# A change to a kernel

A Trainium2 kernel in raw Bass. Each change is traced through the code before it is run; then its result is given, and at the end why.

## The inputs

From the reference program:

~~~python
D_MODEL = 1024
BATCH = 1
SEQ = 256
DEPTH = 2
HEAD_DIM = 64
N_HEADS = D_MODEL // HEAD_DIM
D_FF = 4 * D_MODEL
DECAY_LORA = 64
AAA_LORA = 64
GATE_LORA = 160
N_SHIFT_MIX = 6
BLOCK_Q = 128
N_A_LAYERS = DEPTH // 2
N_B_LAYERS = DEPTH - N_A_LAYERS
NORM_EPS = 1e-6
GN_EPS = 64e-5
N_MIXERS = 2
NEG = -1e30
D_FF_2 = 4 * D_MODEL
RET_HEADS = 4
RET_DK = D_MODEL // RET_HEADS
RET_DV = 2 * RET_DK
RET_CHUNK = 128
RET_THETA = 10000.0
RET_IN = 2 * RET_HEADS * RET_DK + 2 * RET_HEADS * RET_DV
MOBA_HEADS = 8
MOBA_DH = D_MODEL // MOBA_HEADS
MOBA_BLOCK = 256
MOBA_TOPK = 3
MOBA_QCHUNK = 8
ROPE_THETA = 500000.0
ROPE_DIM = MOBA_DH // 4
MOBA_IN = 3 * MOBA_HEADS * MOBA_DH
_drawn_inputs = setup_inputs
def setup_inputs(seed=0):
    out = dict(first_inputs(seed))
    for name, value in second_inputs(seed + 1).items():
        if name != "x":
            out[name + "_2"] = value
    return out
def setup_inputs(seed=0):
    import zlib
    import numpy as np
    out = dict(_drawn_inputs(seed))
    spreads = {}
    factors = {'rwkv_w1': 8.0,
     'rwkv_w2': 8.0,
     'rwkv_a0': 2.977,
     'rwkv_a1': 3.052,
     'rwkv_a2': 3.171,
     'rwkv_k_k': 4.025,
     'rwkv_lnx_w': 2.787,
     'rwkv_lnx_b': 5.155,
     'kv_norm_g': 2.99,
     'k_norm_g': 5.84,
     'attn_norm_g': 5.918,
     'q_norm_g': 6.089,
     'ln_mlp_post_1_2': 2.787,
     'ln_mix_post_1_2': 2.904}
    for name, (base, spread) in spreads.items():
        noise = np.random.default_rng([zlib.crc32(name.encode()), seed]).standard_normal(out[name].shape)
        drawn = base * np.exp(spread * noise) if base else spread * noise
        out[name] = __import__('jax').numpy.asarray(drawn.astype(out[name].dtype))
    for name, factor in factors.items():
        out[name] = (out[name] * factor).astype(out[name].dtype)
    return out
~~~

## The kernel

This version passes the check below. Parts that the changes do not touch are left out, as marked.

~~~python
from contextlib import ExitStack
import numpy as np
import concourse.bass as bass
from concourse import mybir
F32 = mybir.dt.float32
F32R = mybir.dt.float32r
ACT = mybir.ActivationFunctionType
ALU = mybir.AluOpType
AXX = mybir.AxisListType.X
P = 128
D = 1024
T = 256
FF = 4096
MT = T // P
KT = D // P
RAW_RING, SPLIT_RING = 4, 2
UK, UN = 4, 512
NH = 16
HD = 64
# ... lines 20 to 123 left out
def build(nc, a, out):
    with ExitStack() as ctx:
        def sb(name, shape, dt=F32):
            return ctx.enter_context(nc.sbuf_tensor(name, shape, dt))
        def sem(name):
            return ctx.enter_context(nc.semaphore(name))
# ... lines 130 to 145 left out
        psum = [ctx.enter_context(nc.psum_tensor(f"bank{i}", [P, 512], F32)) for i in range(8)]
        def at(off, *dims):
# ... lines 148 to 153 left out
            return v.rearrange(f"p ({' '.join(names)}) -> p {' '.join(names)}", **dict(zip(names, dims)))
# ... lines 155 to 182 left out
        rT, kT, V, G = at(14592, KT, T), at(16640, KT, T), at(18688, MT, D), at(20736, MT, D)
# ... lines 184 to 190 left out
        AR = at(4128, KT * 2, 2, P)
        BE = aT
        Y = at(0, MT, D)
        MB, X2, TI_, TT_ = (at(10496 + 1024 * i, 2, KT, HD) for i in range(4))
        PM = [at(1024, 2, KT, HD), at(8240, 2, KT, HD)]
        MBM = [[at(23296, 2, KT, HD), at(0, 2, KT, HD)], [at(1024, 2, KT, HD), at(9264, 2, KT, HD)]]
        M2 = [at(14592, 4, 3, P), raw[:, 2].rearrange("p k n -> p (k n)")[:, UN:4 * UN].rearrange(
# ... lines 198 to 202 left out
        SA = [at(22784 + 256 * l, 256) for l in range(2)]
        SR = [at(16128 + 256 * l, 256) for l in range(2)]
        S0 = at(23296, KT, P)
# ... lines 206 to 216 left out
        fO, fCAUSAL = at(22192, MT, D), at(7200, 384)
        rDEC, rCOS, rSIN = at(0, RET_H, T), at(1024, T), at(1280, T)
        rQ, rK = at(1536, RET_H, 2, T), at(7168, RET_H, 2, T)
        rV, rG = at(9216, MT, 2 * D), at(13312, MT, 2 * D)
        rA, rB = [at(17408 + 512 * i, 2, T) for i in range(2)], [at(18432 + 512 * i, 2, T) for i in range(2)]
        rPT = [at(o, 384) for o in (19456, 19840, 17408, 17792)]
        RET_BANK = [4, 6, 4, 6]
        POST = at(20224, 2, D)
        PTMP = at(22272, 2, MT, UN)
        mQ, mCOS, mSIN, mSWAP, mCAUSAL = at(0, KT, T), at(2048, T), at(2304, T), at(2560, ROPE), at(2592, 384)
        mTMP, mTMP2 = at(2976, 2, T), at(3488, 2, T)
        mK, mV = at(7168, KT, T), at(9216, MT, D)
        mRB = at(4000, T)
        mL, mE, mPT = at(11264, 2, 384), at(12032, 2, 384), at(12800, 2, 384)
        mO = at(13568, MT, D)
        raw_landed = [sem(f"raw_landed{i}") for i in range(RAW_RING)]
        hi_done, lo_done, unit_used = sem("hi_done"), sem("lo_done"), sem("unit_used")
        acc_read = {"act": sem("acc_read_act"), "dve": sem("acc_read_dve")}
        spread_in, odd_read = sem("spread_in"), sem("odd_read")
        x_in = [sem(f"x_in{i}") for i in range(4)]
        ident_in, const_in, vecs_in, lora_in = sem("ident_in"), sem("const_in"), sem("vecs_in"), sem("lora_in")
        lnrow_in, fox_in, ret_in, moba_in = sem("lnrow_in"), sem("fox_in"), sem("ret_in"), sem("moba_in")
        post_in, out_done = sem("post_in"), sem("out_done")
        ss_done, ms_done, sd_done, rstd_done, xn_ready = (sem(n) for n in (
            "ss_done", "ms_done", "sd_done", "rstd_done", "xn_ready"))
        xn_act = sem("xn_act")
        turned, turned_hi, turned_lo, hT_ready = sem("turned"), sem("turned_hi"), sem("turned_lo"), sem("hT_ready")
        residual, eps_ready = sem("residual"), sem("eps_ready")
        row_ready, half_done = sem("row_ready"), sem("half_done")
        first_columns = sem("first_columns")
        differences, rate_weighted = sem("differences"), sem("rate_weighted")
        pss_done, pms_done, psd_done, ptmp_done = (sem(n) for n in (
            "pss_done", "pms_done", "psd_done", "ptmp_done"))
        up_done, up_low, up_sum, square_done, h_hi, h_lo = (sem(n) for n in (
            "up_done", "up_low", "up_sum", "square_done", "h_hi", "h_lo"))
        dve_step, pool_step = sem("dve_step"), sem("pool_step")
        first_mixed, first_hi, first_lo, mixed, mix_hi, mix_lo, lora1, lora1_act, lora2, lora2_read = (sem(n) for n in (
            "first_mixed", "first_hi", "first_lo", "mixed", "mix_hi", "mix_lo", "lora1", "lora1_act", "lora2", "lora2_read"))
        lw_ready, centred, exps_ready, sq_ready, sums_ready, sums_ms, sums_sd, rn_ready, rn_spread, spread_read = (
            sem(n) for n in ("lw_ready", "centred", "exps_ready", "sq_ready", "sums_ready", "sums_ms", "sums_sd",
                             "rn_ready", "rn_spread", "spread_read"))
        bonus_prod, bonus_sum, bonus_read, prepared, rho_ready, scale_ready = (sem(n) for n in (
            "bonus_prod", "bonus_sum", "bonus_read", "prepared", "rho_ready", "scale_ready"))
        pair_prod, pair_masked, half_prod, half_ready, inv_prod, inv_doubled, step_prod, doubled = (sem(n) for n in (
            "pair_prod", "pair_masked", "half_prod", "half_ready", "inv_prod", "inv_doubled", "step_prod", "doubled"))
        first_masked, level_masked, bonus_copied, bonus_turned = (sem(n) for n in (
            "first_masked", "level_masked", "bonus_copied", "bonus_turned"))
        beta_prod, beta_ready, turn_prod, ti_ready, tt_ready, corner_prod, corner_ready, p1_prod, p1_ready, \
            t12_prod, t12_ready, t22_ready = (sem(n) for n in (
                "beta_prod", "beta_ready", "turn_prod", "ti_ready", "tt_ready", "corner_prod",
                "corner_ready", "p1_prod", "p1_ready", "t12_prod", "t12_ready", "t22_ready"))
        rhs_prod, rhs_ready, sa_prod, sa_ready, y_prod, y_ready, keys_turned, keys_ready, state_prod, \
            state_ready = (sem(n) for n in (
# ... lines 270 to 276 stand in the diff
            "wf_hi", "wf_lo", "f_prod", "f_z", "f_abs", "f_ln", "negc_ready", "zeroed", "bias_in"))
        logits, masked, maxed, expd, e_turned, pt_ready, av_prod, att_out = (sem(n) for n in (
            "logits", "masked", "maxed", "expd", "e_turned", "pt_ready", "av_prod", "att_out"))
        rope_swapped, rope_cos, roped = sem("rope_swapped"), sem("rope_cos"), sem("roped")
        rotated, scores, decayed, ret_prod, ret_ss, ret_ms, ret_sd, ret_out = (sem(n) for n in (
            "rotated", "scores", "decayed", "ret_prod", "ret_ss", "ret_ms", "ret_sd", "ret_out"))
        block = ctx.enter_context(nc.Block())
        def raw_full(u):
            return 16 * (u // RAW_RING + 1)
        @block.sync
        def _(sp):
            def load_unit(name, u, row):
                if u >= RAW_RING:
                    sp.wait_ge(lo_done, 2 * (u - RAW_RING + 1))
                sp.dma_start(raw[:, u % RAW_RING].rearrange("p k n -> p (k n)"), a["w_" + name][row])\
                    .then_inc(raw_landed[u % RAW_RING], 16)
            for q in range(4):
                m, f = q % 2, q // 2
                sp.dma_start(X[:, m, f * UN:(f + 1) * UN], a["x"][:, m, f * UN:(f + 1) * UN]).then_inc(x_in[q], 16)
            sp.dma_start(vecs[:, :, :].rearrange("p v k -> p (v k)"), a["vecs"]).then_inc(vecs_in, 16)
            sp.dma_start(ident[:, :], a["ident"]).then_inc(ident_in, 16)
            load_unit("k", 0, 0)
            load_unit("k", 1, 1)
            for n, dst in (("w1", w1s), ("a1", a1s)):
                sp.dma_start(dst.rearrange("p k n -> p (k n)"), a[n]).then_inc(lora_in, 16)
            load_unit("k", 2, 2)
            load_unit("k", 3, 3)
            sp.dma_start(g1s.rearrange("p k n -> p (k n)"), a["g1"]).then_inc(lora_in, 16)
            for n, dst in (("w2", w2s), ("a2", a2s)):
                for b in range(4):
                    cols, rows = slice(2 * b * P, 2 * (b + 1) * P), slice(b % 2 * LORA, (b % 2 + 1) * LORA)
                    sp.dma_start(dst[rows, cols], a[n][:, cols]).then_inc(lora_in, 16)
            sp.dma_start(g2a[:, :], a["g2a"]).then_inc(lora_in, 16)
            for b in range(4):
                cols = slice(b % 2 * UN, (b % 2 + 1) * UN)
                sp.dma_start(g2b[b * QUARTER:(b + 1) * QUARTER, cols], a["g2b"][:, cols]).then_inc(lora_in, 16)
            for n in CONST_KEEP[1:-1]:
                sp.dma_start(keep[n][:, :], a[n]).then_inc(const_in, 16)
            for name, kt, nn in GEMMS:
                if kt:
                    for i in range(nn * kt // UK):
                        u = U0[name] + i
                        if name == "rwo" and i == 2:
                            sp.wait_ge(y_prod, 8)
                        if name == "rwo" and i == 3:
                            sp.wait_ge(gate_ready, 4)
                        if u >= 4:
                            load_unit(name, u, (0, 2, 1, 3)[i] if name in BY_K else i)
                    continue
                for i in range(MLP_UNITS):
                    load_unit(name, U0[name] + i, i)
            for i in range(4):
                m, h = i // 2, i % 2
# ... lines 330 to 334 left out
        def _(act):
            done = [0]
            def hi_unit(u):
                act.wait_ge(raw_landed[u % RAW_RING], raw_full(u))
                for e in range(2):
                    ks = slice(e * UK // 2, (e + 1) * UK // 2)
# ... lines 341 to 360 left out
            def norm_first():
# ... lines 362 to 368 left out
                for f in range(2):
                    s = slice(f * UN, (f + 1) * UN)
# ... lines 371 to 538 left out
            read_chunk("v", 0, by_token_plain(V))
# ... lines 540 to 566 left out
            read_chunk("v", 1, by_token_plain(V))
# ... lines 568 to 601 left out
            for c in range(2):
                if c:
                    corner(1)
                else:
                    act.wait_ge(kappa_ready, 1)
                for i in range(5):
                    for f in range(2):
                        act.wait_ge(half_prod, 10 * c + 2 * i + f + 1)
                        act.activation(PM[c][:, f], psum[4 + f][:, :].rearrange("p (h s) -> p h s", h=KT), ACT.Copy)\
# ... lines 611 to 621 left out
                for f in range(2):
                    act.wait_ge(doubled, 10 * c + 8 + f + 1)
                    act.activation(PM[c][HD:P, f], TT_[HD:P, f], ACT.Copy).then_inc(t22_ready, 1)
                for f in range(2):
                    act.wait_ge(t12_prod, 2 * c + f + 1)
                    act.activation(PM[c][0:HD, f], psum[6 + f][0:HD, :].rearrange("p (h s) -> p h s", h=KT),
# ... lines 628 to 631 left out
                for g in range(4):
                    G_ = 4 * c + g
                    act.wait_ge(rhs_prod, G_ + 1)
                    act.activation(SR[g % 2], psum[4][:, 0:256], ACT.Copy, scale=-1.0).then_inc(rhs_ready, 1)
# ... lines 636 to 649 left out
                    act.activation(SA[g % 2], psum[4][:, 256:512], ACT.Copy).then_inc(sa_ready, 1)
# ... lines 651 to 787 left out
        def _(dve):
# ... lines 789 to 794 left out
            def lo_unit(u):
                for e in range(2):
                    ks = slice(e * UK // 2, (e + 1) * UK // 2)
# ... lines 798 to 825 left out
            def norm_first():
# ... lines 827 to 830 left out
                for f in range(2):
                    s = slice(f * UN, (f + 1) * UN)
# ... lines 833 to 900 left out
            def post_norm(i, ue, bank0, row):
# ... lines 902 to 917 left out
                for m in range(MT):
# ... lines 919 to 921 left out
                    if m and i < 3:
# ... lines 923 to 925 left out
                        for h, signal in enumerate((first_columns, residual)):
                            s = slice(h * T, (h + 1) * T)
# ... lines 928 to 945 left out
            def head_means(i, scale, eps):
                r, bank = (rn, 2) if i == 0 else (frn, 4)
                dve.wait_ge(sums_ready, i + 1)
                dve.tensor_scalar(r, psum[bank][:, 0:T], scale, eps, ALU.mult, ALU.add).then_inc(sums_ms, 1)
# ... lines 950 to 1002 left out
            def mix_to_lo(j, order, half):
                dve.wait_ge(mix_hi, j)
                s = slice(half * KT, (half + 1) * KT)
                dve.tensor_tensor(XL[:, s], XM[order % 2], XH[:, s].bitcast(F32), ALU.subtract).then_inc(mix_lo, 1)
            def first_to_lo(b):
                dve.wait_ge(first_hi, b + 1)
                s = slice(2 * b, 2 * b + 2)
                dve.tensor_tensor(XL[:, s], XM[0][:, s], XH[:, s].bitcast(F32), ALU.subtract).then_inc(first_lo, 1)
            for b in range(4):
                s = slice(2 * b, 2 * b + 2)
# ... lines 1013 to 1077 left out
            dve.tensor_tensor(AR[:, :, 0], kk16, E1[:, :, 0:P], ALU.mult).then_inc(prepared, 1)
# ... lines 1079 to 1091 left out
            def prepare(c):
# ... lines 1093 to 1099 left out
                for f in range(2):
                    dve.wait_ge(ti_ready, 2 * c + f + 1)
                    dve.transpose(TT_[:, f], TI_[:, f]).then_inc(tt_ready, 1)
            def level(c, i, work):
                for f in range(2):
                    n = 10 * c + 2 * i + f
                    rows = slice(0, P if i < 4 else HD)
                    dve.wait_ge(inv_prod, n + 1)
                    dve.tensor_tensor(TI_[rows, f], TI_[rows, f], bank8(6 + f)[rows], ALU.subtract).then_inc(inv_doubled, 1)
                    if i < 4:
                        dve.wait_ge(inv_doubled, n + 1)
                        dve.transpose(TT_[:, f], TI_[:, f]).then_inc(doubled, 1)
                    else:
                        dve.wait_ge(step_prod, 2 * c + f + 1)
                        dve.tensor_tensor(TT_[:, f], TT_[:, f], bank8(f), ALU.subtract).then_inc(doubled, 1)
                work(i)
            def pair_mask(c, g):
# ... lines 1117 to 1119 left out
                if c == 0 and g < 2:
                    dve.wait_ge(cleared, g + 1)
                for h in range(4):
                    dve.wait_ge(pair_prod, 4 * G_ + h + 1)
                    b = psum[h][:, 0:3 * P].rearrange("p (b t) -> p b t", b=3)
                    for rows, ts in ((slice(0, HD), slice(0, HD)), (slice(0, P), slice(HD, P))):
                        ins = dve.tensor_tensor(M2[g % 2][rows, h, :, ts], b[rows, :, ts], pm[rows, :, ts], ALU.mult)
                    ins.then_inc(pair_masked, 1)
            def state(g):
                dve.wait_ge(state_prod, g + 1)
                for pp in range(2):
                    p = 2 * g + pp
                    dve.scalar_tensor_tensor(S0[:, p], psum[7][:, pp * P:(pp + 1) * P], state_scale[:, p:p + 1],
                                             keep["head_blocks"][:, :], ALU.mult, ALU.mult).then_inc(state_ready, 1)
            def group_norm(r, part):
# ... lines 1135 to 1151 left out
                elif part == 4:
                    dve.wait_ge(gate_ready, r + 1)
                    step(dve.tensor_tensor(y2, y2, G[:, r // 2, (r % 2) * UN:(r % 2 + 1) * UN], ALU.mult))
                else:
                    v = W[:, (r % 2) * UN:(r % 2 + 1) * UN] if r >= 2 else V[:, 0, r * UN:(r + 1) * UN]
                    dve.tensor_tensor(y2, y2, v, ALU.add)\
                        .then_inc(y_done, 1)
            def first_work(i):
                for q in {0: (0,), 4: (1,)}.get(i, ()):
                    dve.wait_ge(acc_read["act"], READ_COUNT[CHUNK0["r"] + q][1])
                    s = slice(q * KT, (q + 1) * KT)
                    dve.tensor_tensor(AR[:, s, 1], r16[:, s], E1[:, s, 1:LW], ALU.mult).then_inc(rho_ready, 1)
                if i == 4:
                    dve.wait_ge(rho_ready, 2)
                    dve.wait_ge(kappa_ready, 1)
                    dve.wait_ge(lo_done, 2 * (U0["rwo"]))
                    for p in range(KT):
                        ins = dve.scalar_tensor_tensor(BONUS[:, p].rearrange("p (c t) -> p c t", c=2),
                                                       AR[:, 2 * p:2 * p + 2, 1], gain("r_k", p),
# ... lines 1171 to 1178 left out
            dve.wait_ge(kappa_ready, 1)
# ... lines 1180 to 1226 left out
            def normed_keys(b):
                dve.wait_ge(rn_spread, 4 + b + 1)
                for f in range(2):
                    s = slice(f * HD, (f + 1) * HD)
                    ins = dve.tensor_tensor(fKP[s, 2 * b + f:NH:8], bank_kt(4 + b)[s], fK[s, b:KT:4], ALU.mult)
                ins.then_inc(spread_read, 1)
            def normed_queries(f, b):
                dve.wait_ge(rn_spread, 8 + b + 1)
                s = slice(f * HD, (f + 1) * HD)
# ... lines 1236 to 1365 left out
            def rope(i, name, src, b):
                s = slice(2 * b, 2 * b + 2)
# ... lines 1368 to 1378 left out
                    read_scaled(name, src, n)
                lo_upto(U0[after] + 3)
                rope(i, name, src, 0)
                rope(i, name, src, 1)
                lo_upto(U0[after] + 4)
                rope(i, name, src, 2)
                rope(i, name, src, 3)
            lo_upto(U0["mo"] + 1)
            attention(NH, MOBA_H, MOBA_D ** -0.5, mL, mCAUSAL, MOBA_D, mO, "mo")
            post_norm(2, U0["mo"] + 4, 0, 0)
            turn_lo("mlp3", (0, 1))
            lo_upto(U0["mlp3"] + 2)
            turn_lo("mlp3", (2, 3))
            mlp(3, None)
            post_norm(3, U0["mlp3"] + MLP_UNITS, 2, 1)
        @block.gpsimd
        def _(pool):
            pool.wait_ge(const_in, 16 * (len(CONST_KEEP) - 2))
            pool.wait_ge(sums_ready, 1)
            pool.dma_start(SPREAD0.rearrange("p k f -> p (k f)"), a["head_spread"]).then_inc(spread_in, 16)
            pool.wait_ge(prepared, 4)
            pool.wait_ge(exps_ready, 2)
            pool.tensor_tensor(k16, k16, E2[:, :, 1:LW], ALU.mult).then_inc(kappa_ready, 1)
            def level_masks(c):
                masks = keep["scan_masks"][:, :].rearrange("p (i s) -> p i s", s=HD)
                pool.wait_ge(ti_ready, 2 * c + 2)
                for i in range(1, 5):
                    for f in range(2):
                        pool.wait_ge(beta_ready, 2 * c + f + 1)
                        if i >= 2:
                            pool.wait_ge(half_prod, 10 * c + 2 * (i - 2) + f + 1)
                        pool.tensor_tensor(MBM[c][i % 2][:, f], MB[:, f], masks[:, 2 + i:3 + i].broadcast_to((P, KT, HD)),
                                           ALU.mult).then_inc(level_masked, 1)
            def gate(r):
                c, cols, n = r // 2, slice((r % 2) * UN, (r % 2 + 1) * UN), 3 * r
                v, gt = V[:, c, cols], G[:, c, cols]
                w = W[:, cols] if c else v
                bs = bonus[:, c * NH + (r % 2) * 8:c * NH + (r % 2) * 8 + 8]
                if c == 0:
                    pool.wait_ge(y_prod, 2 * r + 2)
                    pool.wait_ge(state_prod, 2 * r + 2)
                else:
                    pool.wait_ge(half_prod, 18)
                pool.tensor_tensor(w.rearrange("p (h d) -> p h d", h=8), v.rearrange("p (h d) -> p h d", h=8),
                                   bs.unsqueeze(2).broadcast_to((P, 8, HD)), ALU.mult).then_inc(pool_step, 1)
                pool.wait_ge(pool_step, n + 1)
                pool.tensor_tensor(w, w, LNROW[:, 1, cols], ALU.add).then_inc(pool_step, 1)
                pool.wait_ge(pool_step, n + 2)
                pool.tensor_tensor(w, w, gt, ALU.mult).then_inc(pool_step, 1)
                pool.wait_ge(pool_step, n + 3)
                pool.tensor_tensor(gt, gt, LNROW[:, 0, cols], ALU.mult).then_inc(gate_ready, 1)
            pool.wait_ge(kappa_ready, 1)
            level_masks(0)
# ... lines 1432 to 1440 stand in the diff
            gate(0)
# ... lines 1442 to 1447 stand in the diff
            pool.dma_start(fCAUSAL, a["causal"]).then_inc(fox_in, 16)
            pool.dma_start(SPREAD.rearrange("p k f -> p (k f)"), a["head_spread"]).then_inc(spread_in, 16)
            pool.memset(fKP, 0.0).then_inc(zeroed, 1)
            pool.wait_ge(zeroed, 1)
            pool.wait_ge(negc_ready, 1)
            for f in range(2):
                pool.dma_start(fKP[HD * (1 - f):HD * (1 - f) + 1, f:NH:2, :], negc[8 * f:8 * f + 8, :])\
                    .then_inc(bias_in, 16)
            for f in (1, 0):
                if f:
                    pool.wait_ge(sums_ready, 3)
                else:
                    pool.wait_ge(odd_read, 4)
                pool.dma_start(fQ2[f][HD * (1 - f):HD * (1 - f) + 1].rearrange("p k t -> p (k t)"), a["ones_row"])\
                    .then_inc(bias_in, 16)
            pool.wait_ge(h_lo, 8 * MLP_STEPS)
            for n, dst in (("ret_decay", at(0, RET_H * T)), ("ret_cos", rCOS), ("ret_sin", rSIN)):
                pool.dma_start(dst, a[n]).then_inc(ret_in, 16)
            for i in range(2):
                pool.dma_start(POST[:, i], a[ROWS[2 + i]].partition_broadcast(P)).then_inc(post_in, 16)
            pool.wait_ge(h_lo, 12 * MLP_STEPS)
            for n, dst, k in (("rope_cos", mCOS, ROPE), ("rope_sin", mSIN, ROPE), ("rope_swap", mSWAP, P),
                              ("causal", mCAUSAL, P)):
                pool.dma_start(dst[0:k], a[n]).then_inc(moba_in, 16)
            pool.wait_ge(residual, 24)
            for i in range(2):
                pool.dma_start(POST[:, i], a[ROWS[4 + i]].partition_broadcast(P)).then_inc(post_in, 16)
        @block.tensor
        def _(pe):
            def turn(name, src, banks=None):
                i = TI[name]
                kt = TURNS[i][2]
                for b in banks or range(kt // 2):
                    if name == "reo" and b in (2, 3):
                        pe.wait_ge(turned_lo, SPLIT0[i] + b - 1)
                    if name == "reo" and b in (6, 7):
                        pe.wait_ge(turned_lo, SPLIT0[i] + b - 3)
                    for j in range(2):
                        for m in range(MT):
                            k = 2 * b + j
                            ins = pe.transpose(psum[turn_bank(name, b)][:, j * T + m * P:j * T + (m + 1) * P],
                                               src[:, m, k * P:(k + 1) * P], ident[:, :])
                    ins.then_inc(turned, 1)
            def turn_first():
                for f in range(2):
                    pe.wait_ge(xn_ready, f + 1)
                    pe.wait_ge(xn_act, f + 1)
                    turn("rwkv", XN, (2 * f, 2 * f + 1))
            def feed(name, f):
                pe.wait_ge(residual, RESIDUALS[name] - 2 * (1 - f))
                turn(name, X, (2 * f, 2 * f + 1))
            def feed_by_rows(name):
                for m in range(MT):
# ... lines 1501 to 1514 left out
            def spread_row(col, bank, c0, rows):
                for m in range(MT):
                    ins = pe.matmul(psum[bank][0:rows, c0 + m * P:c0 + (m + 1) * P],
# ... lines 1518 to 1537 left out
            def chunk(name, n, form, half=0, kts=KT, ready=None, by_rows=False, mids=(), parts=None):
# ... lines 1539 to 1542 left out
                for kg in range(kts // UK):
# ... lines 1544 to 1548 left out
                    for k in range(UK):
# ... lines 1550 to 1570 left out
                        if form == "token":
                            for m in range(MT):
                                ins = passes(psum[(g % 2) * 2 + m][:, :], (XH, XL), (whi, wlo),
                                             (slice(None), x, slice(m * P, (m + 1) * P)),
                                             (slice(None), s, k), first, last)
                        else:
                            for f in range(UK):
                                o = psum[(g % 2) * 2 + f // 2][:, (f % 2) * T:(f % 2 + 1) * T]
                                ins = passes(o, (whi, wlo), (XH, XL),
                                             (slice(None), s, k, slice(f * P, (f + 1) * P)),
                                             (slice(None), x), first and f % 2 == 0, last and f % 2 == 1)
                        if k % 2:
                            ins.then_inc(unit_used, 1)
                    if by_rows and kg == kts // UK - 1:
                        pe.wait_ge(lo_done, 2 * u + 2)
                        for m in range(MT):
                            for k in range(UK):
                                x = (half * KT + kg * UK + k) % (2 * KT)
                                ins = passes(psum[(g % 2) * 2 + m][:, :], (XH, XL), (whi, wlo),
                                             (slice(None), x, slice(m * P, (m + 1) * P)),
                                             (slice(None), s, k), False, k == UK - 1)
# ... lines 1592 to 1598 left out
            def mlp(i, after):
                b, name, t0 = U0[f"mlp{i}"], f"mlp{i}", 4 * MLP_STEPS * i
                def up(u, j, kg):
                    for k2 in range(0, UK, 2):
                        kt = kg * UK + k2
                        pe.wait_ge(lo_done, 2 * u + k2 // 2 + 1)
                        if j == 0 and kt == 0 and i >= 2:
# ... lines 1606 to 1608 left out
                            for bank, wh, wl, e in w:
                                if e == 0:
                                    pe.matmul(bank[:, 0:T], wh, XH[:, 0], start=True, stop=False)
                                pe.matmul(bank[:, 0:T], wl, XH[:, e], start=False, stop=False)
                            pe.wait_ge(turned_lo, SPLIT0[TI[name]] + 1)
                            for bank, wh, _, e in w:
                                if e == 0:
                                    pe.matmul(bank[:, T:2 * T], wh, XL[:, 0], start=False, stop=False)
                                else:
                                    ins = pe.matmul(bank[:, :], wh, XHL[:, 1].rearrange("p h t -> p (h t)"),
# ... lines 1619 to 1623 left out
                        for f in range(UK):
                            t = 4 * j + f
                            bank = psum[up_bank(t)]
# ... lines 1627 to 1630 left out
                            cols = slice(f * P, (f + 1) * P)
                            for e in range(2):
                                pe.matmul(bank[:, :], whi[:, u % SPLIT_RING, k2 + e, cols],
                                          XHL[:, kt + e].rearrange("p h t -> p (h t)"), start=(kt + e == 0), stop=False)
                            for e in range(2):
                                ins = pe.matmul(bank[:, 0:T], wlo[:, u % SPLIT_RING, k2 + e, cols], XH[:, kt + e],
# ... lines 1637 to 1641 left out
                def down(u, n, j):
# ... lines 1643 to 1646 left out
                    for q in range(UK * MT):
# ... lines 1648 to 1652 left out
                        ins = passes(psum[2 + 2 * n + m][:, :], (XH, XL), (whi, wlo),
                                     (slice(None), KT + 4 * (j % 2) + k, slice(m * P, (m + 1) * P)),
                                     (slice(None), u % SPLIT_RING, k), j == 0 and k == 0, end and k == UK - 1)
# ... lines 1656 to 1682 left out
            def head_spread(i, r):
                pe.wait_ge(rn_ready, i + 1)
                pe.wait_ge(spread_in, 16 if i == 0 else 32)
                for p in range(KT):
                    q, j = p // 4, p % 4
                    rows = slice(32 * j, 32 * j + 32)
# ... lines 1689 to 1760 left out
            def low_rank(q, w2, t1):
                for half in range(2):
# ... lines 1763 to 1766 left out
                    for j in range(2):
                        for e in range(2):
                            b = 2 * half + e
                            p, rows = 2 * b + j, slice(e * LORA, (e + 1) * LORA)
# ... lines 1771 to 1786 left out
            def gates():
# ... lines 1788 to 1792 left out
                for b in range(4):
                    m, n, rows = b // 2, b % 2, slice(b * QUARTER, (b + 1) * QUARTER)
# ... lines 1795 to 1798 left out
            def half_tiles(c, f, blk):
                rows, ts = slice(f * HD, (f + 1) * HD), slice(c * P + blk * HD, c * P + (blk + 1) * HD)
                return rows, ts, slice(blk * HD, (blk + 1) * HD)
            def prepare(c):
# ... lines 1803 to 1808 left out
                for turned_ in range(2):
# ... lines 1810 to 1812 left out
                    for p in range(KT):
                        for f, blk in ((0, 0), (1, 1), (0, 1), (1, 0)):
                            rows, ts, cols = half_tiles(c, f, blk)
                            o = psum[4 + 2 * turned_ + f][cols, p * HD:(p + 1) * HD]
                            be, kap = BE[rows, p, ts], AR[rows, 2 * p + c, 0, cols]
                            ins = pe.matmul(o, kap if turned_ else be, be if turned_ else kap, start=(p == 0),
                                            stop=(p == KT - 1))
                            if p == KT - 1 and (f, blk) in ((0, 1), (1, 0)):
                                ins.then_inc(turn_prod if turned_ else beta_prod, 1)
                if c == 0:
                    pe.wait_ge(acc_read["act"], READ_COUNT[CHUNK0["r"]][1])
                if c:
                    pe.wait_ge(pair_masked, 16)
                for p in range(KT):
                    for f in range(2):
                        rows, ts, _ = half_tiles(c, f, 0)
                        ins = pe.matmul(psum[f][0:HD, p * HD:(p + 1) * HD], BE[rows, p, ts], AR[rows, 2 * p + c, 0, HD:P],
                                        start=(p == 0), stop=(p == KT - 1))
                        if p == KT - 1:
                            ins.then_inc(corner_prod, 1)
            def r_tiles():
                g = CHUNK0["r"] + 1
                pe.wait_ge(acc_read["act"], READ_COUNT[g - 2][1])
                for kt in range(KT):
                    u, k = U0["r"] + 2 + kt // UK, kt % UK
                    pe.wait_ge(lo_done, 2 * u + k // 2 + 1)
                    for f in range(UK):
                        o = psum[2 + f // 2][:, (f % 2) * T:(f % 2 + 1) * T]
                        ins = passes(o, (whi, wlo), (XH, XL),
                                     (slice(None), u % SPLIT_RING, k, slice(f * P, (f + 1) * P)), (slice(None), kt),
                                     kt == 0 and f % 2 == 0, kt == KT - 1 and f % 2 == 1)
                    if k % 2:
                        ins.then_inc(unit_used, 1)
                    yield kt
            prepare(0)
            r_second = r_tiles()
            for _ in range(3):
                next(r_second)
            def both(bank, w, x, f, blocks=2):
                for p in range(KT):
                    for blk in range(blocks):
                        rows = slice(blk * HD, (blk + 1) * HD)
                        ins = pe.matmul(psum[bank][rows, p * HD:(p + 1) * HD], w[rows, f, p], x[rows, f, p],
                                        start=(p == 0), stop=(p == KT - 1))
                return ins
            def pair_products(c, g):
                G_ = 4 * c + g
                if g:
                    pe.wait_ge(pair_masked, 4 * G_)
                for pp in range(2):
                    p = 2 * g + pp
                    for s, src in enumerate((kT, BE)):
                        for f in range(2):
                            rows = slice(f * HD, (f + 1) * HD)
                            b = psum[2 * pp + f]
                            w = src[rows, p, c * P:(c + 1) * P]
                            if s == 0:
                                pe.matmul(b[:, 0:2 * P], w, AR[rows, 2 * p + c], start=True, stop=False)
# ... lines 1871 to 1881 stand in the diff
                for i in range(5):
                    for f in range(2):
                        n = 10 * c + 2 * i + f
                        if i == 0:
                            pe.wait_ge(ti_ready, 2 * c + f + 1)
                            pe.wait_ge(first_masked, 2 * c + f + 1)
                            pe.wait_ge(corner_ready, 2 * c + f + 1)
                            pe.wait_ge(beta_ready, 2 * c + f + 1)
                        else:
                            pe.wait_ge(inv_doubled, n - 1)
                            pe.wait_ge(level_masked, 8 * c + 2 * (i - 1) + f + 1)
                        both(4 + f, MBM[c][i % 2], TI_, f).then_inc(half_prod, 1)
                    if c == 0 and i < 4:
                        next(r_second)
                    for f in range(2):
                        n = 10 * c + 2 * i + f
                        pe.wait_ge(half_ready, n + 1)
                        if i:
                            pe.wait_ge(doubled, n - 1)
                        else:
                            pe.wait_ge(tt_ready, 2 * c + f + 1)
                        both(6 + f, TT_, PM[c], f, 2 if i < 4 else 1).then_inc(inv_prod, 1)
                        if i == 4:
                            both(f, PM[c], TT_, f).then_inc(step_prod, 1)
                    if c == 0 and i == 0:
                        next(r_second)
                for f in range(2):
                    pe.wait_ge(inv_doubled, 10 * c + 8 + f + 1)
                    for p in range(KT):
                        ins = pe.matmul(psum[4 + f][HD:P, p * HD:(p + 1) * HD], X2[0:HD, f, p], TI_[0:HD, f, p],
                                        start=(p == 0), stop=(p == KT - 1))
                    ins.then_inc(p1_prod, 1)
                for f in range(2):
                    pe.wait_ge(doubled, 10 * c + 8 + f + 1)
                    pe.wait_ge(p1_ready, 2 * c + f + 1)
                    for p in range(KT):
                        ins = pe.matmul(psum[6 + f][0:HD, p * HD:(p + 1) * HD], X2[HD:P, f, p], TT_[HD:P, f, p],
                                        start=(p == 0), stop=(p == KT - 1))
                    ins.then_inc(t12_prod, 1)
                if c == 0:
                    pe.wait_ge(kappa_ready, 1)
                    pe.wait_ge(rho_ready, 1)
                    pe.wait_ge(acc_read["act"], READ_COUNT[CHUNK0["r"] + 1][1])
                pair_products(c, 0)
                pe.wait_ge(t12_ready, 2 * c + 2)
                pe.wait_ge(t22_ready, 2 * c + 2)
                if c == 0:
                    pe.wait_ge(bonus_prod, 1)
                    for p in range(KT):
                        q, j = p // 4, p % 4
                        ins = pe.matmul(psum[7][32 * j:32 * j + 32, 0:T], keep["head_window"][:, 14 - 2 * q:46 - 2 * q],
                                        BONUS[:, p], start=(q == 0), stop=(q == 1))
                    ins.then_inc(bonus_sum, 1)
                    pe.wait_ge(rho_ready, 2)
                for g in range(4):
                    G_ = 4 * c + g
                    if G_:
                        pe.wait_ge(sa_ready, G_)
                    if c:
                        pe.wait_ge(state_ready, 2 * g + 2)
                        carried(c, g, 4, 0)
# ... lines 1943 to 1950 stand in the diff
                        for q in range(2):
                            ins = pe.transpose(psum[7][:, T + q * P:T + (q + 1) * P], rn[:, q * P:(q + 1) * P], ident[:, :])
                        ins.then_inc(bonus_turned, 1)
                    if g < 3:
                        pair_products(c, g + 1)
                    if c == 0:
                        if g:
                            pe.wait_ge(keys_ready, g)
                        for s, src in enumerate((BE, kT)):
                            for pp in range(2):
                                k = (2 * s + pp) * P
# ... lines 1962 to 1975 stand in the diff
                    if c:
# ... lines 1977 to 1988 stand in the diff
                        if g == 0:
                            pe.wait_ge(bonus_read, 2)
                        else:
                            pe.wait_ge(state_ready, 2 * g)
                        for pp in range(2):
                            o = psum[7][:, pp * P:(pp + 1) * P]
                            pe.matmul(o, KB[:, pp], SA[g % 2][:, pp * P:(pp + 1) * P], start=(pp == 0), stop=False)
                            ins = pe.matmul(o, KB[:, 2 + pp], V[:, 0, (2 * g + pp) * P:(2 * g + pp + 1) * P],
                                            start=False, stop=(pp == 1))
                        ins.then_inc(state_prod, 1)
            pe.wait_ge(y_done, 3)
            turn("rwo", Y, (0, 1))
            def both_columns(name, ready, ahead, after=None):
                for kg in range(2):
                    for n in range(2):
                        g, u = CHUNK0[name] + n, U0[name] + 2 * kg + n
                        if kg == 0:
                            pe.wait_ge(acc_read["act"], READ_COUNT[g - 2][1])
                        by_rows = after is None and kg == 1 and n == 1
                        if kg == 0 and n == 0:
                            for b in range(2):
                                pe.wait_ge(lo_done, 2 * u + b + 1)
                                pe.wait_ge(turned_hi, SPLIT0[TI[name]] + b + 1)
                                for k in (2 * b, 2 * b + 1):
                                    for m in range(MT):
                                        o, x = psum[(g % 2) * 2 + m][:, :], XH[:, k, m * P:(m + 1) * P]
                                        pe.matmul(o, x, whi[:, u % SPLIT_RING, k], start=(k == 0), stop=False)
                                        pe.matmul(o, x, wlo[:, u % SPLIT_RING, k], start=False, stop=False)
                                pe.wait_ge(turned_lo, SPLIT0[TI[name]] + b + 1)
                                for k in (2 * b, 2 * b + 1):
                                    for m in range(MT):
                                        ins = pe.matmul(psum[(g % 2) * 2 + m][:, :], XL[:, k, m * P:(m + 1) * P],
                                                        whi[:, u % SPLIT_RING, k], start=False, stop=False)
                                ins.then_inc(unit_used, 1)
                            continue
                        for q in range(UK * MT):
                            k, m = (q % UK, q // UK) if by_rows else (q // MT, q % MT)
                            kt = kg * UK + k
                            if m == 0 and k % 2 == 0:
                                pe.wait_ge(lo_done, 2 * u + k // 2 + 1)
                            if n == 0 and m == 0 and k % 2 == 0:
                                ready(kt // 2)
                            if n == 1 and kt == 1 and m == 0:
                                ahead()
                            if n == 1 and kt == 7 and m == 0 and after:
                                feed(after, 0)
                            ins = passes(psum[(g % 2) * 2 + m][:, :], (XH, XL), (whi, wlo),
                                         (slice(None), kt, slice(m * P, (m + 1) * P)), (slice(None), u % SPLIT_RING, k),
                                         kt == 0, kt == KT - 1)
                            if by_rows and q == UK - 1:
                                ins.then_inc(half_done, 1)
                            if not by_rows and m and k % 2:
# ... lines 2041 to 2053 left out
            def query_sums_and_forget():
# ... lines 2055 to 2058 left out
                for k in range(KT):
                    cols = slice(k * NH, (k + 1) * NH)
# ... lines 2061 to 2229 left out
~~~

## The check

Each version is built for the chip and then run in the instruction-level simulator with its race detector on. The run must end, and the outputs must be finite and agree with the reference within bounds. A version can fail by a data race, a semaphore race, a deadlock, NaN or inf, wrong values, a read of memory that it has not written, or a refusal by the build. The simulator fills memory that was never written with NaN and refuses most reads of bytes that still belong to an earlier tile. The race detector takes semaphore waits and drains, with what follows from them, as order. Queue order serves between TensorE's matmuls and transposes, except in the row-tile case below; on another engine it does not order a compute instruction's write after an earlier compute instruction's read, whatever the distance. It also counts as data races, when nothing orders them, two engines on one PSUM bank and 32-partition quadrant, reads included; two matmuls from different row tiles of one tiling mode into one bank and quadrant; and two Pool instructions in which different Q7 cores both read or both write the same 16 partitions, the cores being counted from each operand's start partition. A wait on an engine's compute instruction covers its earlier compute instructions. Most reads of SBUF or PSUM bytes last written under another tensor's name are refused, padding included.

## Change 1, to the kernel above

~~~diff
--- before.py
+++ after.py
@@ -270,7 +270,7 @@
                 "rhs_prod", "rhs_ready", "sa_prod", "sa_ready", "y_prod", "y_ready",
                 "keys_turned", "keys_ready", "state_prod", "state_ready"))
         rest_ready, rate_ready = sem("rest_ready"), sem("rate_ready")
-        kappa_ready, cleared = sem("kappa_ready"), sem("cleared")
+        kappa_ready, cleared, tail_zeroed = sem("kappa_ready"), sem("cleared"), sem("tail_zeroed")
         y_centred, y_squared, gn_ms, gn_sd, y_done, gate_ready = (sem(n) for n in (
             "y_centred", "y_squared", "gn_ms", "gn_sd", "y_done", "gate_ready"))
         wf_hi, wf_lo, f_prod, f_z, f_abs, f_ln, negc_ready, zeroed, bias_in = (sem(n) for n in (
@@ -1432,9 +1432,14 @@
             pool.wait_ge(level_masked, 8)
             pool.wait_ge(rho_ready, 2)
             pool.memset(M2[0][HD:P, :, :, 0:HD].rearrange("p h b t -> p (h b) t"), 0.0).then_inc(cleared, 1)
+            def zero_tail(c):
+                pool.wait_ge(t12_prod, 2 * c + 2)
+                pool.wait_ge(t22_ready, 2 * c + 2)
+                pool.memset(TT_[HD:P].rearrange("p f h s -> p (f h s)"), 0.0).then_inc(tail_zeroed, 1)
             pool.wait_ge(lo_done, 2 * (U0["rwo"]))
             for i in range(2):
                 pool.dma_start(LNROW[:, i], a[ROWS[i]].partition_broadcast(P)).then_inc(lnrow_in, 16)
+            zero_tail(0)
             pool.wait_ge(bonus_sum, 1)
             pool.memset(M2[1][HD:P, :, :, 0:HD].rearrange("p h b t -> p (h b) t"), 0.0).then_inc(cleared, 1)
             pool.wait_ge(lnrow_in, 32)
@@ -1442,6 +1447,8 @@
             level_masks(1)
             for r in range(1, 4):
                 gate(r)
+            pool.wait_ge(gate_ready, 4)
+            zero_tail(1)
             pool.wait_ge(h_lo, 4 * MLP_STEPS)
             pool.dma_start(wf.rearrange("p k n -> p (k n)"), a["wf"]).then_inc(fox_in, 16)
             pool.dma_start(fbias[0:NH, :], a["f_bias"]).then_inc(fox_in, 16)
@@ -1871,11 +1878,13 @@
                             else:
                                 pe.matmul(b[:, 2 * P:3 * P], w, AR[rows, 2 * p + c, 1], start=False, stop=True)\
                                     .then_inc(pair_prod, 1)
+            TOKEN_HALVES = (slice(0, HD), slice(HD, P))
             def carried(c, g, bank, which):
                 for pp in range(2):
                     p = 2 * g + pp
-                    pe.matmul(psum[bank][:, pp * P:(pp + 1) * P], AR[:, 2 * p + c, which], S0[:, p],
-                              start=(pp == 0), stop=False)
+                    for t in TOKEN_HALVES:
+                        pe.matmul(psum[bank][t, pp * P:(pp + 1) * P], AR[:, 2 * p + c, which, t], S0[:, p],
+                                  start=(pp == 0), stop=False)
             for c in range(2):
                 if c:
                     prepare(1)
@@ -1943,8 +1952,9 @@
                     for h in range(4):
                         hd = (4 * g + h) * HD
                         pe.wait_ge(pair_masked, 4 * G_ + h + 1)
-                        ins = pe.matmul(psum[4][:, h * HD:(h + 1) * HD], M2[g % 2][:, h, 0], V[:, c, hd:hd + HD],
-                                        start=(c == 0 and h == 0), stop=(h == 3))
+                        for t in TOKEN_HALVES:
+                            ins = pe.matmul(psum[4][t, h * HD:(h + 1) * HD], M2[g % 2][:, h, 0, t], V[:, c, hd:hd + HD],
+                                            start=(c == 0 and h == 0), stop=(h == 3))
                     ins.then_inc(rhs_prod, 1)
                     if c == 0 and g == 0:
                         pe.wait_ge(bonus_copied, 1)
@@ -1962,14 +1972,13 @@
                                 ins = pe.transpose(psum[6][:, k:k + P], src[:, 2 * g + pp, 0:P], ident[:, :])
                         ins.then_inc(keys_turned, 1)
                     pe.wait_ge(rhs_ready, G_ + 1)
+                    if g == 0:
+                        pe.wait_ge(tail_zeroed, c + 1)
                     for h in range(4):
                         p, f = 2 * g + h // 2, h % 2
-                        pe.matmul(psum[4][0:HD, 256 + h * HD:256 + (h + 1) * HD], TT_[0:HD, f, p],
-                                  SR[g % 2][0:HD, h * HD:(h + 1) * HD], start=(h == 0), stop=(h == 3))
-                    for h in range(4):
-                        p, f = 2 * g + h // 2, h % 2
-                        ins = pe.matmul(psum[4][HD:P, 256 + h * HD:256 + (h + 1) * HD], PM[c][:, f, p],
-                                        SR[g % 2][:, h * HD:(h + 1) * HD], start=(h == 0), stop=(h == 3))
+                        for t, w in zip(TOKEN_HALVES, (TT_, PM[c])):
+                            ins = pe.matmul(psum[4][t, 256 + h * HD:256 + (h + 1) * HD], w[:, f, p],
+                                            SR[g % 2][:, h * HD:(h + 1) * HD], start=(h == 0), stop=(h == 3))
                     ins.then_inc(sa_prod, 1)
                     if G_:
                         pe.wait_ge(y_ready, G_)
@@ -1977,12 +1986,14 @@
                         carried(c, g, 5, 1)
                     for h in range(4):
                         hd = (4 * g + h) * HD
-                        pe.matmul(psum[5][:, h * HD:(h + 1) * HD], M2[g % 2][:, h, 1], V[:, c, hd:hd + HD],
-                                  start=(c == 0 and h == 0), stop=False)
+                        for t in TOKEN_HALVES:
+                            pe.matmul(psum[5][t, h * HD:(h + 1) * HD], M2[g % 2][:, h, 1, t], V[:, c, hd:hd + HD],
+                                      start=(c == 0 and h == 0), stop=False)
                     pe.wait_ge(sa_ready, G_ + 1)
                     for h in range(4):
-                        ins = pe.matmul(psum[5][:, h * HD:(h + 1) * HD], M2[g % 2][:, h, 2],
-                                        SA[g % 2][:, h * HD:(h + 1) * HD], start=False, stop=(h == 3))
+                        for t in TOKEN_HALVES:
+                            ins = pe.matmul(psum[5][t, h * HD:(h + 1) * HD], M2[g % 2][:, h, 2, t],
+                                            SA[g % 2][:, h * HD:(h + 1) * HD], start=False, stop=(h == 3))
                     ins.then_inc(y_prod, 1)
                     if c == 0:
                         pe.wait_ge(keys_ready, g + 1)
~~~

### Trace

1. The diff, hunk by hunk.
- Semaphores: `tail_zeroed` is added.
- Pool: `zero_tail(c)` waits `t12_prod` 2c+2 and `t22_ready` 2c+2, then memsets `TT_[HD:P]` to 0. The first call sits between the LNROW DMAs and the `M2[1]` memset. The second follows `gate(3)` and a new wait `gate_ready` 4.
- `carried`: each 128-row output is split into rows 0:64 and 64:128 (banks 4 and 5).
- First products into `psum[4][:, 0:256]`: the same split.
- SA products into bank 4 columns 256:512: the two loops are merged. The TT_ operand grows from `TT_[0:HD]` to all 128 rows, and its SR operand likewise. `tail_zeroed` c+1 is awaited at g == 0.
- Y products into bank 5: the same split.

2. Semaphore budget. The printed declarations give roughly 155 names, and the change makes one more. The Trainium skill's overview gives 256 on the core, of which some are reserved, so it likely fits. Only Pool increments `tail_zeroed`, once per c, so each wait value is met by one increment.

3. Are the halves legal and equal in value? `AR[:, 2p+c, which, t]` is [128, 64], and `M2[g % 2][:, h, 0, t]` is [128, 64]. With K = 128 and M = 64, the outputs start at partition 0 or 64. Columns of lhsT become output partitions, so `t` on both sides keeps each token in its place. The rhs shapes are unchanged: `S0[:, p]` is 128 wide, V is 64 wide.

4. Do the start flags clear a partial sum? The Trainium skill's PSUM page says a first matmul clears the whole 2 KiB bank over only the quadrants it writes. For c=0, h=0, t=0 clears quadrants 0 and 1 of bank 4, and t=1 clears quadrants 2 and 3. Both come before h=1, whose writes find clear bits and overwrite. For c=1, `carried` with pp=0 starts in both halves, pp=1 overwrites columns 128:256, and the h products accumulate with start False. In the SA group, h=0 starts once per half. The rhs half in columns 0:256 loses only its bits, and ACT has already read it, by `pe.wait_ge(rhs_ready, G_ + 1)`. Bank 5 follows the same pattern, and its SA part has start False everywhere. Closed.

5. Could row tiles collide in one bank and quadrant? The new matmuls all span 128 rows, so within the 128x64 mode there is only one row tile. The old SA matmul with 64 rows is gone. Earlier 64-row work in bank 4 (`both(4 + f, ...)`, then the p1 product into `[HD:P]`) is separated from the group loop by `p1_ready`, `t12_ready` and `t22_ready`. Nothing new mixes row tiles.

6. Values of the enlarged SA product. The TT_ rows 64:128 contribute 0 times SR rows 64:128. SR is written on all rows by `act.activation(SR[g % 2], psum[4][:, 0:256], ...)`, and bank 4 has all 128 rows written by the two halves. The added term is finite zero. TT_ and its memset are the same view of the same allocation, so the name agrees.

7. Can the memset hit a live reader of `TT_[HD:P]` at c=0? The last readers and writers before it are: the DVE subtract at i=4 (`doubled` 9 and 10), PE `both(f, PM[c], TT_, f)` with two blocks, PE t12 with `TT_[HD:P, f, p]`, and the ACT copy into `PM[c][HD:P, f]`. PE waits `doubled` 10 before its second t12 product, so `t12_prod` 2 covers DVE's writes and all earlier PE reads. `t22_ready` 2 covers both ACT copies. At c=1 the values are 4 and 4, each count rising by two per c. Closed by the two waits in `zero_tail`. Lines 611 to 621 and 628 to 631 are left out; no printed wait suggests a later reader of the tail ahead of the memset.

8. Can DVE rewrite TT_ for c=1 while PE reads it, or before the memset lands? `dve.transpose(TT_[:, f], TI_[:, f])` waits `ti_ready` 3 and 4. The code that raises `ti_ready` is left out; its input is `turn_prod`, raised by PE's `prepare(1)`. That comes after all four c=0 groups and hence after `tail_zeroed` 1 was awaited. On the printed chain, both hazards close.

9. Pool cores. The memset starts at partition 64, so its cores count from there, unlike a full-height Pool instruction. The check treats different cores both reading, or both writing, the same 16 partitions as a race when nothing orders them. Before `zero_tail(0)`: the full-height masks are closed by `pool.wait_ge(level_masked, 8)`, and the `M2[0]` memset starts at 64 too. After it: the `M2[1]` memset also starts at 64. Then `gate(0)` is full-height and waits `y_prod` 2; PE raised that after awaiting `tail_zeroed` 1 and the masks that needed `cleared` 2. Before `zero_tail(1)`: `gate_ready` 4 covers all gate work. After it: the `fKP` memset follows `h_lo` 4*MLP_STEPS, far downstream of PE's wait for `tail_zeroed` 2. All four full-height neighbours are ordered.

10. Deadlock at c=0? Pool reaches `zero_tail(0)` after `rho_ready` 2 and `lo_done` 2*U0["rwo"]. DVE's bonus work waits on that same `lo_done`, and PE awaits `bonus_prod` before g=0, so the level is reached without the SA products. `t12_prod` 2 is raised before PE's wait as well. `cleared` 2 now comes after the tail memset. It gates the mask of g=1, and PE's g=0 needs only `pair_masked` 1 to 4, which need `cleared` 1. No cycle.

11. Deadlock at c=1? Before `tail_zeroed` 2, Pool must finish `gate(0)`, `level_masks(1)` and gates 1 to 3. Gate 1 needs `y_prod` 4 and `state_prod` 4, both from c=0. Gates 2 and 3 need only `half_prod` 18, which is the end of level i=3 at c=1. None needs a `y_prod` above 4. PE raises `t12_prod` 4 before its g=0 wait. Level masks need `ti_ready` 4, `beta_ready` and `half_prod` up to 16, all raised earlier. Free of a cycle.

12. Does the second memset erase the gates' result W? W's address is left out. W is already written from `half_prod` 18, while TT_ is still used by the i=4 level and t12, so an overlap would already break those. The memset touches only TT_'s own 1024 columns.

13. Weighing. The riskiest new access is the Pool memset of `TT_[HD:P]`, against PE, ACT and DVE on one side and full-height Pool work on the other. It is closed by `t12_prod`, `t22_ready`, `gate_ready` 4 and PE's `tail_zeroed` wait. The start flags per half and the zero term keep the values. The residual doubt is the left-out lines around `ti_ready` and the address of W. The forecast is a pass.

Verdict before the run: it passes the check (chance of passing: 88 in 100).

### Result

The version passed the check. It also gave the right result on a Trainium2 chip.

## Why change 1 passed

A near version failed with a data race:

~~~text
RaceCondition: Serialization hazard (Pool instruction with Q7 core 4 writing SBUF partitions 64-79 then Pool instruction with Q7 core 0 writing SBUF partitions 64-79): the earlier instruction is Pool instruction #44 and engine Pool is only synchronized with Pool instructions through #43 when the current instruction issues; two Q7 cores both reading, or both writing, the same 16 SBUF partitions at the same time can corrupt data and hang the Pool engine (seen on trn2 hardware). Make the Pool engine wait for the earlier instruction's completion before it issues the current one.
Earlier instruction:
[cut]
~~~

From that version to this one:

~~~diff
--- before.py
+++ after.py
@@ -1448,4 +1448,5 @@
             for r in range(1, 4):
                 gate(r)
+            pool.wait_ge(gate_ready, 4)
             zero_tail(1)
             pool.wait_ge(h_lo, 4 * MLP_STEPS)
~~~

The change could most easily have broken at `zero_tail(1)`. Its memset of `TT_[HD:P]` starts at partition 64, so Q7 core 0 writes partitions 64-79. The last instruction of `gate(3)`, `pool.tensor_tensor(gt, gt, LNROW[:, 0, cols], ALU.mult).then_inc(gate_ready, 1)`, is full-height, so core 4 writes those partitions.

Inside a gate, `pool.wait_ge(pool_step, n + 3)` covers the three earlier instructions, but nothing there waits for the fourth. `pool.wait_ge(gate_ready, 4)` does. The waits in `zero_tail` name only `t12_prod` and `t22_ready`, which are PE and ACT work and do not follow from that gate.

The near version lacks exactly this line. Its message says that core 4 and core 0 write partitions 64-79 and that Pool is synchronized only through #43. The printed part of the message does not name the instructions, but the code does: `pool.wait_ge(pool_step, n + 3)` in `gate(3)` covers every Pool instruction before the final multiply, so #44 is that multiply, and the next Pool instruction is the memset. The rule comes from the message and the check. The Trainium skill's GPSIMD page also says that consecutive Pool instructions are no barrier between cores.

At c=0 the memsets beside `zero_tail(0)` also start at 64, and `gate(0)` waits `y_prod` 2, which PE raises after awaiting `tail_zeroed` 1.

The trace in hindsight. The forecast was right. Step 9 decided it: cores counted from the operand's start, full-height gates before a memset at partition 64, and "`gate_ready` 4 covers all gate work". The near version's run bears that out. Recounted: `t12_prod` and `t22_ready` reach 2 and 4, `half_prod` 18 is level i=3, f=1 at c=1, the last level mask needs 16, and `TT_` holds 1024 columns.

Step 7 rested partly on left-out lines for other readers of the tail, step 8 on the unseen code that raises `ti_ready`, and step 12 on the unseen address of W. The pass settles these for the check, and the right chip result agrees.

To carry over. When a Pool instruction whose operand starts at partition 64 is added after full-height Pool work, map each one's Q7 cores from its own start partition. Then find the Pool wait that covers the last earlier instruction, not only the one before it.
